# A change to a kernel

A Trainium2 kernel in raw Bass. Each change is traced through the code before it is run; then its result is given, and at the end why.

## The inputs

From the reference program:

~~~python
D_MODEL = 1024
BATCH = 1
SEQ = 512
DEPTH = 2
DEC_BATCH = 8
DEC_SEQ = 1
PAST_LEN = 4096
PAGE_SIZE = 128
N_MEM = 256
E_SSM = D_MODEL // 2
SSM_GROUP = 16
N_SSM_GROUPS = E_SSM // SSM_GROUP
SSM_STATE = 64
DT_MIN = 1e-3
DT_MAX = 1e-1
E_CONV = D_MODEL // 2
CONV_WIDTH = 31
E_XATT = D_MODEL // 2
N_XHEADS = 4
XHEAD_DIM = E_XATT // N_XHEADS
EPS = 1e-6
IN_SIZES = (E_SSM, E_SSM, 2 * E_CONV, E_CONV, E_XATT, E_XATT, D_MODEL, D_MODEL, D_MODEL)
IN_TOTAL = int(sum(IN_SIZES))
IN_SPLITS = [int(v) for v in np.cumsum(IN_SIZES)[:-1]]
kernel_name = "s5_conformer_memxattn_gated_hybrid_step"
~~~

The reference program's inputs, by name, type and shape:

~~~text
x_prompt: float32 [1, 512, 1024]
x_sample: float32 [8, 1, 1024]
mem_prompt: float32 [1, 256, 1024]
state_ssm_re: float32 [2, 8, 32, 64]
state_ssm_im: float32 [2, 8, 32, 64]
state_conv: float32 [2, 8, 30, 512]
cache_mem_k: float32 [2, 8, 256, 4, 128]
cache_mem_v: float32 [2, 8, 256, 4, 128]
norm_g: float32 [2, 1024]
w_in: float32 [2, 1024, 6656]
ssm_a_re: float32 [2, 32, 64]
ssm_a_im: float32 [2, 32, 64]
ssm_log_dt: float32 [2, 32]
ssm_b_re: float32 [2, 32, 64, 16]
ssm_b_im: float32 [2, 32, 64, 16]
ssm_c_re: float32 [2, 32, 16, 64]
ssm_c_im: float32 [2, 32, 16, 64]
ssm_d: float32 [2, 512]
w_glu: float32 [2, 512, 512]
b_glu: float32 [2, 512]
w_br_ssm: float32 [2, 512, 1024]
conv_w: float32 [2, 31, 512]
conv_b: float32 [2, 512]
conv_ln_g: float32 [2, 512]
conv_ln_b: float32 [2, 512]
w_br_conv: float32 [2, 512, 1024]
mem_norm_g: float32 [2, 1024]
w_k: float32 [2, 1024, 512]
w_v: float32 [2, 1024, 512]
w_br_xatt: float32 [2, 512, 1024]
w_out: float32 [2, 1024, 1024]
final_norm_g: float32 [1024]
~~~

## The kernel

This version passes the check below. Parts that the changes do not touch are left out, as marked.

~~~python
from contextlib import ExitStack
import concourse.bass as bass
from concourse import mybir
F32 = mybir.dt.float32
F32R = mybir.dt.float32r
ALU = mybir.AluOpType
ACT = mybir.ActivationFunctionType
AX = mybir.AxisListType
P = 128
D = 1024
SEQ = 512
LAYERS = 2
NB = 8
MEM = 256
KT = D // P
E = 512
ET = E // P
HEADS = 4
G, H, S = 32, 16, 64
Q = G // 2
QH = Q // 2
T = 8
C = SEQ // T
TAPS = 31
HC = 4 * C + 4
EPS = 1e-6
SCALE = P ** -0.5
# ... lines 28 to 34 stand in the diff
PI_BELOW = 3.1415925
ROUND = 12582912.0
class Steps:
    def __init__(self, eng, sem):
        self.eng, self.sem, self.n = eng, sem, 0
    def run(self, ins, behind=0):
        self.n += 1
        ins.then_inc(self.sem, 1)
        if behind < self.n:
            self.eng.wait_ge(self.sem, self.n - behind)
# ... lines 45 to 47 left out
def build(nc, x_prompt, x_sample, mem_prompt, state_ssm_re, state_ssm_im, state_conv, cache_mem_k,
          cache_mem_v, norm_g, w_in, ssm_a_re, ssm_a_im, ssm_log_dt, ssm_b_re, ssm_b_im, ssm_c_re,
          ssm_c_im, ssm_d, w_glu, b_glu, w_br_ssm, conv_w, conv_b, conv_ln_g, conv_ln_b, w_br_conv,
          mem_norm_g, w_k, w_v, w_br_xatt, w_out, final_norm_g, y_prompt, y_sample, ssm_re_p, ssm_im_p,
          conv_p, mem_k_p, mem_v_p, ssm_re_s, ssm_im_s, conv_s):
    ctx = ExitStack()
    def sb(name, shape, dt=F32):
        return ctx.enter_context(nc.sbuf_tensor(name, shape, dt))
    def sem(name):
        return ctx.enter_context(nc.semaphore(name))
    with ctx:
        xT = sb("xT", [P, KT, 2, HC])
        h_hi = sb("h_hi", [P, KT, 2, HC], F32R)
        h_lo = sb("h_lo", [P, KT, 2, HC], F32R)
        w_hi = sb("w_hi", [P, 2, KT * P], F32R)
        w_lo = sb("w_lo", [P, 2, KT * P], F32R)
        w_st = sb("w_st", [P, 2, KT * P])
        wd_at = nc.sbuf_base
        w_dir = sb("w_dir", [P, 2, 12 * P])
        q = sb("q", [P, ET, 2, HC])
        sg = sb("sg", [P, 2, 2, HC])
# ... lines 69 to 71 left out
        vec = sb("vec", [P, 88])
# ... lines 73 to 79 left out
        s0 = sb("s0", [P, 2, NB, Q])
# ... lines 81 to 90 left out
        r_at = nc.sbuf_base
        rlen = 13312
        rreg = sb("rreg", [P, rlen])
        assert v_at == z_at + 4 * 12 * 2 * HC
        def at(base, off, limit, name, shape, dt=F32):
            n = 1
            for d in shape[1:]:
                n *= d
            assert off + n <= limit, (name, off + n, limit)
            return nc.alloc_sbuf_tensor_at(name, shape, dt, offset=base + 4 * off)
        def zr(name, off, shape):
            return at(z_at, off, 12 * 2 * HC, name, shape)
        def ur(name, off, shape):
            return at(u_at, off, ET * 2 * HC, name, shape)
        def rr(name, off, shape):
            return at(r_at, off, rlen, name, shape)
        z = zr("z", 0, [P, 3, ET, 2, HC])
        m_hi = at(z_at, 0, 10**6, "m_hi", [P, KT, 2, HC], F32R)
        m_lo = at(z_at, KT * 2 * HC, 10**6, "m_lo", [P, KT, 2, HC], F32R)
# ... lines 110 to 121 left out
        cT = zr("cT", 1536, [P, 2, Q, H])
# ... lines 123 to 125 left out
        xsrow = rr("xsrow", 6144, [NB, D])
        memn0 = rr("memn0", 7168, [P, KT, MEM])
        memn = rr("memn", 4224, [P, KT, MEM])
        memg = rr("memg", 6272, [P, KT, MEM])
        kb = rr("kb", 0, [P, 4, 2, E])
        ktok = rr("ktok", 4096, [P, 2, E])
        ps = rr("ps", 4096, [32, MEM])
        pm = zr("pm", 5216, [P, 2, NB, 32])
        qrow = zr("qrow", 4608, [NB, E])
        qs = zr("qs", 5120, [P, HEADS, NB])
        qk = zr("qk", 5152, [P, 2, E])
        sK = zr("sK", 6176, [P, 2, NB * HEADS])
        vtok = rr("vtok", 5120, [P, 2, E])
        kT = rr("kT", 6144, [P, HEADS, MEM])
        pr = rr("pr", 7168, [P, 2, HEADS, MEM])
        oxs = rr("oxs", 7168, [32, E])
        pT = rr("pT", 9216, [P, HEADS, 2, SEQ])
        sq = rr("sq", 0, [P, KT, 2, HC])
        ht = rr("ht", 9216, [P, 2, 2, HC])
        rs = rr("rs", 10256, [P, 2, HC])
        U = rr("U", 0, [P, Q, 2, UC])
        wl = rr("wl", 2560, [P, QH, 2, 2 * S])
        V = rr("V", 4608, [P, 2, QH, T + 1, H])
        Mt = rr("Mt", 6912, [P, G // 2, T * H])
# ... lines 150 to 168 stand in the diff
        acc_ps = [ctx.enter_context(nc.psum_tensor(f"acc{i}", [P, 2, 512], F32)) for i in range(2)]
        mp = ctx.enter_context(nc.psum_tensor("mp", [P, 4, 512], F32))
        u_dram = nc.dram_tensor("u_scratch", (E, 2, HC), F32).ap()
        y_dram = nc.dram_tensor("y_scratch", (E, 2, HC), F32).ap()
        k_dram = nc.dram_tensor("k_scratch", (G, H, T * H), F32).ap()
        m_dram = nc.dram_tensor("m_scratch", (P, KT * MEM), F32).ap()
        w_loaded = [sem(f"w_loaded{i}") for i in range(2)]
        w_staged_free = sem("w_staged_free")
# ... lines 177 to 179 left out
        dve_steps = sem("dve_steps")
        act_steps = sem("act_steps")
        loop_steps = sem("loop_steps")
        sm = {n: sem(n) for n in """
            x_in mem_in consts x_tr x_ev mem_sq mem_var mem_rt mem_nrm mem_tr mem_ev mem_out fin_used
            fin_var fin_rt fin_y fin_tr fin_ev fin_out0 fin_out1 fin_out2 fin_out3 fin_out_s""".split()}
        entered = {e: sem(f"entered_{e}") for e in ("sp", "pe")}
        per = """
            dt_in=16 dt_wide=1 p_in=176 c_in=128 b_in=64 s_in=32 mg_in=16 sq_done=8 sq_used=1 var_done=1
            rstd_done=1 ht_done=8 hhi_done=8 h_done=1 par_tr=1 par_ev=1 c_tr=1 c_ev=1 s0_tr=1 s0_ev=1 memg_done=1
            kv_used=6 kv_ev=2 kT_tr=1 kT_ev=1 kv_out=32 q_ev=4 dt_exp=1 sin_arg=1 par_act=1 sc_done=4
            nb_done=4 exp_done=4 p_norm=4 pT_tr=4 pT_ev=4 pv_done=1 pv_ev=1 kb_in0=64 kb_in1=64 kb_in2=64 kb_in3=64
            qs_done=1 qrow_tr=1 qrow_ev=1 bc_done=8 kq_done=8 scs_done=1 nbs_done=1 exps_done=1 ps_norm=1 psT_tr=1 pm_ev=1 pvs_done=8
            oxs_ev=1 oxT_tr=1 ox_done=1 u_ev=4 u_out=16 U_clear=1 U_in=192 val_ev=8 v_done=4 v_last_done=4
            wt_done=2 w_tr=2 wl_ev=2 s_done=2 s_free=2 V_done=2 k_done=2 k_free=2 k_ev=2 k_out=32 m_clear=1
# ... lines 195 to 202 stand in the diff
        def wait(eng, l, name, value):
# ... lines 204 to 214 stand in the diff
        assert n == UNITS
        for d in (use, unit):
            d["vb"] -= 4
        def acc(i):
            return cv[:, i, 0, :, 0:HC]
# ... lines 220 to 225 left out
        def _(sp):
            xp = x_prompt[0].rearrange("(c i s) d -> s c i d", s=2, i=4)
            for s in range(2):
# ... lines 229 to 237 stand in the diff
                wo = w_out[l].rearrange("(k p) c -> p k c", p=P)
                def section(name, pairs, cols, first=0, src=win):
                    sp.sem_inc(entered["sp"], 1)
                    with sp.Fori(first, first + pairs) as it:
                        for k, col in enumerate(cols):
                            ring_load(src[:, :, bass.ds(col(it), P)], k, l * UNITS + unit[name] + it * 2 + k)
                def straight(c0):
                    return [lambda it, k=k: (it * 2 + k) * P + c0 for k in range(2)]
# ... lines 246 to 254 left out
                for r0, n, src in rows:
                    sp.dma_start(prow[r0:r0 + n, :], src).then_inc(sm["p_in"], 16)
                sp.dma_start(cwrow[:, :], conv_w[l].rearrange("k (i c) -> (k i) c", c=P)).then_inc(sm["p_in"], 16)
                sp.dma_start(drow[:, :], ssm_d[l].rearrange("(q x) -> q x", x=2 * H)).then_inc(sm["p_in"], 16)
                def kv_load(i):
                    src = (w_k, w_v)[i // 4][l].rearrange("(k p) c -> p k c", p=P)
                    if i >= 2:
                        if i - 2 == 3:
                            wait(sp, l, "acc_ready0", 1)
                        else:
                            wait(sp, l, "kv_used", i - 1 - (i > 5))
                    sp.dma_start(w_dir[:, i % 2, 0:2 * E].rearrange("p (k c) -> p k c", c=E),
                                 src[:, 2 * (i % 4):2 * (i % 4) + 2, :]).then_inc(d_loaded[i % 2], 16)
# ... lines 268 to 279 left out
                for ri, src in enumerate((state_ssm_re, state_ssm_im)):
                    sp.dma_start(srow[:, ri, :], src[l].rearrange("b (q e) p -> (b q) (e p)", e=2)).then_inc(sm["s_in"], 16)
# ... lines 282 to 296 left out
                wait(sp, l, "acc_ready1", 1)
# ... lines 298 to 314 left out
                sp.sem_inc(entered["sp"], 1)
# ... lines 316 to 336 left out
                section("za", 2, straight(E))
                toeplitz(1)
                section("zb", 1, straight(4 * E))
                sp.dma_start(conv_s[l, :, 0:TAPS - 2, :], state_conv[l, :, 1:TAPS - 1, :]).then_inc(sm["vo_out"], 16)
# ... lines 341 to 350 left out
                sp.dma_start(u[:, :, :, :].rearrange("p i a c -> p i (a c)"), y_dram.rearrange("(i p) a c -> p i (a c)", p=P)).then_inc(sm["y_in"], 16)
                section("zb", 1, straight(4 * E), first=1)
                wait(sp, l, "acc_done", 4)
# ... lines 354 to 393 stand in the diff
                wait(sp, l, "vo_out", 48)
                sp.sem_inc(entered["sp"], 1)
            yp = y_prompt[0].rearrange("(c i s) d -> s i c d", s=2, i=4)
# ... lines 397 to 406 left out
        def _(pool):
# ... lines 408 to 412 left out
            pool.sem_inc(w_staged_free, 2)
            with pool.Fori(0, LAYERS) as l:
                def low(slot, n):
                    pool.wait_ge(w_hi_done, n + 1)
                    pool.tensor_tensor(w_lo[:, slot, :], w_st[:, slot, :], w_hi[:, slot, :].bitcast(F32),
                                       ALU.subtract).then_inc(w_staged_free, 1)
                def pairs(name, first, count):
                    with pool.Fori(first, first + count) as it:
                        for k in range(2):
                            low(k, l * UNITS + unit[name] + it * 2 + k)
                def glu_v(i):
                    wait(pool, l, "val_ev", 2 * i + 2)
                    for a in range(2):
                        blk = vx[:, bass.ds(i, 1), 8 + 4 * a:12 + 4 * a, 4:4 + C].rearrange("p i b c -> p (i b) c")
                        pool.tensor_tensor(blk, blk, sg[:, i % 2, a, 0:4 * C].rearrange("p (b c) -> p b c", c=C), ALU.mult)
                    s = v_s[:, i, :].rearrange("p (a c) -> p a c", a=2)
                    pool.tensor_tensor(s, s, sg[:, i % 2, :, 4 * C:HC], ALU.mult).then_inc(sm["v_done"], 1)
                    wait(pool, l, "v_done", i + 1)
                    pool.sem_inc(sm["sg_free"], 1)
                pairs("v", 0, 2)
                glu_v(0)
                pairs("q", 0, 1)
                glu_v(1)
                pairs("q", 1, 1)
                pairs("u", 0, 2)
                pairs("vb", 2, 2)
                glu_v(2)
                pairs("zx", 0, 1)
                glu_v(3)
# ... lines 442 to 448 stand in the diff
            def transpose(out, in_, n):
                return pe.transpose(out, in_, ident[0:n, 0:n])
            pe.wait_ge(sm["consts"], 3)
# ... lines 452 to 472 left out
            with pe.Fori(0, LAYERS) as l:
                def split_product(pair, use_n, slot, n, hi, lo, tiles_done=None):
                    pe.wait_ge(w_staged_free, n + 3)
                    wait(pe, l, f"acc_free{pair}", use_n + 1)
                    for k in range(KT):
                        if tiles_done and k >= KT - 2:
                            wait(pe, l, tiles_done, k + 1)
                        for p, (w, x) in enumerate(((w_hi, hi), (w_lo, hi), (w_hi, lo))):
                            for a in range(2):
                                last = pe.matmul(acc_ps[pair][:, a, 0:HC], w[:, slot, k * P:(k + 1) * P], x[:, k, a, :],
                                                 start=(k == 0 and p == 0), stop=(k == KT - 1 and p == 2))
                    last.then_inc(acc_ready[pair], 1)
                def in_section(name, first, pairs):
                    pe.sem_inc(entered["pe"], 1)
# ... lines 487 to 501 left out
                for i in range(8):
                    wait(pe, l, f"d_loaded{i % 2}", 16 * (i // 2 + 1))
                    if i % 4 == 0:
                        wait(pe, l, f"acc_free{i // 4}", 1)
# ... lines 506 to 510 left out
                    if i % 4 == 3:
                        last.then_inc(acc_ready[i // 4], 1)
# ... lines 513 to 518 left out
                last.then_inc(sm["s0_tr"], 1)
# ... lines 520 to 523 left out
                last.then_inc(sm["c_tr"], 1)
# ... lines 525 to 527 left out
                wait(pe, l, "c_ev", 1)
# ... lines 529 to 532 left out
                last.then_inc(sm["kT_tr"], 1)
                in_section("v", 1, 1)
                in_section("q", 0, 2)
                def scores(i):
                    if i < 2:
                        wait(pe, l, "q_ev", 4)
                        wait(pe, l, "kT_ev", 1)
                        wait(pe, l, "s0_ev", 1)
                        if i:
                            wait(pe, l, "qrow_ev", 1)
                            pe.sem_inc(entered["pe"], 1)
# ... lines 544 to 585 left out
                pe.sem_inc(entered["pe"], 1)
# ... lines 587 to 596 left out
                pe.sem_inc(entered["pe"], 1)
# ... lines 598 to 608 left out
                pe.sem_inc(entered["pe"], 1)
# ... lines 610 to 627 left out
                def lag_matrices(f):
                    wait(pe, l, "V_done", f + 1)
                    wait(pe, l, *(("ox_done", 1), ("s_free", 2))[f])
                    pe.sem_inc(entered["pe"], 1)
# ... lines 632 to 678 left out
                in_section("zb", 0, 1)
                wait(pe, l, "acc_done", ET)
                wait(pe, l, "vs_ev", 1)
                for i in range(ET):
                    for a in range(2):
                        last = pe.matmul(mp[:, a, 0:HC], ones[:, :], acc(i)[:, a, :], start=(i == 0), stop=(i == ET - 1))
                last.then_inc(sm["mean_done"], 1)
                in_section("zb", 1, 1)
# ... lines 687 to 692 left out
                for g in range(2):
                    wait(pe, l, f"d_loaded{g}", 80)
                    for j in range(2):
                        wait(pe, l, f"acc_free{j}", use["glu"] // 2 + g + 1)
                        for k in range(ET):
                            for a in range(2):
                                last = pe.matmul(acc_ps[j][:, a, 0:HC], w_dir[:, g, k * 2 * P + j * P:k * 2 * P + (j + 1) * P],
# ... lines 700 to 720 stand in the diff
                    for k in range(2):
                        split_product(k, it + use["out"] // 2, k, l * UNITS + unit["out"] + it * 2 + k, m_hi, m_lo, "m_done")
            for k in range(KT):
# ... lines 724 to 742 left out
        def _(act):
# ... lines 744 to 767 left out
            with act.Fori(0, LAYERS) as l:
                def high(slot, loads):
                    act.wait_ge(w_loaded[slot], loads * 16)
                    act.copy(w_hi[:, slot, :], w_st[:, slot, :]).then_inc(w_hi_done, 1)
                def section(name, first, pairs, evac, bump=None):
                    with act.Fori(first, first + pairs) as it:
                        for k in range(2):
                            wait(act, l, f"acc_ready{k}", it + use[name] // 2 + 1)
                            high(k, l * (UNITS // 2) + unit[name] // 2 + it + 2)
                            evac(it, k)
                high(0, l * (UNITS // 2) + 1)
                high(1, l * (UNITS // 2) + 1)
                wait(act, l, "var_done", 1)
                act.activation(rs[:, :, :], rs[:, :, :], ACT.Sqrt).then_inc(sm["rstd_done"], 1)
                for k in range(KT):
                    wait(act, l, "ht_done", k + 1)
                    act.copy(h_hi[:, k, :, :], ht[:, k % 2, :, :]).then_inc(sm["hhi_done"], 1)
                wait(act, l, "par_ev", 1)
                act.activation(tiny[:, 0, :], vec[:, 64:80], ACT.Exp).then_inc(sm["dt_exp"], 1)
# ... lines 787 to 789 left out
                wait(act, l, "acc_ready0", 1)
                act.copy(ktok[:, :, :], acc_ps[0][:, :, :]).then_inc(sm["kv_ev"], 1)
                wait(act, l, "kv_ev", 1)
                act.sem_inc(acc_free[0], 1)
                wait(act, l, "acc_ready1", 1)
# ... lines 795 to 802 stand in the diff
                    act.copy(tile(q, it * 2 + k), acc_ps[k][:, :, 0:HC]).then_inc(acc_free[k], 1)
                def to_v(i):
                    name = "v" if i < 2 else "vb"
                    base = l * (UNITS // 2) + unit[name] // 2 + i + 2
                    wait(act, l, "acc_ready0", use[name] // 2 + i + 1)
                    high(0, base)
                    wait(act, l, "sg_free", i + 1)
                    act.activation(sg[:, i % 2, :, :], acc_ps[0][:, :, 0:HC], ACT.Sigmoid).then_inc(sm["val_ev"], 1)
                    wait(act, l, "val_ev", 2 * i + 1)
                    act.sem_inc(acc_free[0], 1)
                    wait(act, l, "acc_ready1", use[name] // 2 + i + 1)
                    high(1, base)
                    for a in range(2):
                        act.copy(vx[:, i, 8 + 4 * a:12 + 4 * a, 4:4 + C], acc_ps[1][:, a, 0:4 * C].rearrange("p (b c) -> p b c", c=C))
                    act.copy(v_s[:, i, :].rearrange("p (a c) -> p a c", a=2), acc_ps[1][:, :, 4 * C:HC]).then_inc(sm["val_ev"], 1)
# ... lines 818 to 823 stand in the diff
                act.sem_inc(sm["q_ev"], 4)
                def exps(i):
                    wait(act, l, "nb_done", i + 1)
                    if i >= 2:
                        wait(act, l, "pT_tr", i - 1)
                    for hd in range(HEADS):
                        last = act.activation(pr[:, i % 2, hd, :], mp[:, 2 * (i % 2) + hd // 2, (hd % 2) * MEM:(hd % 2 + 1) * MEM],
                                              ACT.Exp, bias=stat[:, 16 + 4 * i + hd:17 + 4 * i + hd], scale=SCALE,
                                              accum_out=stat[:, 32 + 4 * i + hd:33 + 4 * i + hd])
                    last.then_inc(sm["exp_done"], 1)
                def keep_probabilities(i):
                    wait(act, l, "pT_tr", i + 1)
                    act.copy(pT[:, :, :, i * P:(i + 1) * P],
# ... lines 837 to 839 left out
                act.copy(qrow[:, :], mp[0:NB, 2, :]).then_inc(sm["qrow_ev"], 1)
                exps(0)
                exps(1)
                wait(act, l, "s0_ev", 1)
                wait(act, l, "par_ev", 1)
                def to_u(it, k):
                    act.copy(tile(u, it * 2 + k), acc_ps[k][:, :, 0:HC]).then_inc(acc_free[k], 1)
# ... lines 847 to 852 left out
                wait(act, l, "acc_free1", use["u"] // 2 + 3)
# ... lines 854 to 857 left out
                act.copy(g3(q), mp[:, :, :].rearrange("p h (a c) -> p h a c", a=2)).then_inc(sm["pv_ev"], 1)
# ... lines 859 to 863 left out
                def to_z(x):
                    def evac(it, k):
                        act.activation(tile(z[:, x, :, :, :], it * 2 + k), acc_ps[k][:, :, 0:HC], ACT.Silu).then_inc(acc_free[k], 1)
# ... lines 867 to 869 left out
                act.copy(oxs[:, :], mp[0:32, 2, :]).then_inc(sm["oxs_ev"], 1)
                def turned_inputs(f):
                    wait(act, l, "w_tr", f + 1)
                    for ri in range(2):
                        last = act.copy(wl[:, :, :, ri * S:(ri + 1) * S].rearrange("p q e s -> p (q e) s"),
# ... lines 875 to 884 left out
                section("zx", 1, 1, to_z(2))
# ... lines 886 to 888 left out
                section("za", 0, 2, to_z(0))
                gelu_outputs(1)
                section("zb", 0, 1, to_z(1))
                for i in range(ET):
                    wait(act, l, "cent_done", i + 1)
                    act.activation(lsq(i), acc(i), ACT.Square).then_inc(sm["lsq_done"], 1)
                section("zb", 1, 1, to_z(1))
                wait(act, l, "lvar_done", 1)
                act.activation(lst[:, :, :], lst[:, :, :], ACT.Sqrt).then_inc(sm["lrstd_done"], 1)
# ... lines 898 to 920 stand in the diff
                with act.Fori(0, 3) as it:
                    for k in range(2):
                        wait(act, l, f"acc_ready{k}", it + use["out"] // 2 + 1)
                        high(k, l * (UNITS // 2) + unit["out"] // 2 + it + 2)
# ... lines 925 to 929 left out
            for i in range(4):
# ... lines 931 to 933 left out
                act.copy(yrow[:, i % 2, :], mp[:, 2 * (i % 2):2 * (i % 2) + 2, :].rearrange("p b c -> p (b c)")).then_inc(sm["fin_ev"], 1)
            act.wait_ge(sm["fin_tr"], 5)
            act.copy(ysr[:, :], mp[0:NB, 0:2, :].rearrange("p b c -> p (b c)")).then_inc(sm["fin_ev"], 1)
        @block.vector
        def _(dve):
            steps = Steps(dve, dve_steps)
            run = steps.run
            def tt(out, a, b, op, behind=0):
                run(dve.tensor_tensor(out, a, b, op), behind)
# ... lines 943 to 946 left out
            def cmul(dr, di, xr, xi, yr, yi, a, b):
                tt(a, xr, yr, ALU.mult)
                tt(b, xi, yi, ALU.mult)
                tt(b, a, b, ALU.subtract)
                tt(a, xr, yi, ALU.mult)
                tt(di, xi, yr, ALU.mult)
                tt(di, a, di, ALU.add)
                run(dve.tensor_copy(dr, b))
            dve.wait_ge(sm["mem_sq"], 1)
            ts(stat[:, 6:8], stat[:, 0:2], 1.0 / D, EPS, ALU.mult, ALU.add)
# ... lines 957 to 961 left out
            dve.wait_ge(sm["consts"], 3)
            tt(eye2[:, :], ident[0:2 * H, 0:H], ident[0:2 * H, H:2 * H], ALU.add)
            steps.clear()
# ... lines 965 to 970 stand in the diff
                dve.tensor_copy(prow[64:80, :].rearrange("q (e p) -> q e p", e=2),
                                dtrow[64:80, :].unsqueeze(2).to_broadcast([16, 2, S])).then_inc(sm["dt_wide"], 1)
                wait(dve, l, "par_tr", 1)
                run(dve.tensor_copy(vec[:, :], mp[:, 2, 0:88]))
                run(dve.tensor_copy(cw[:, :], mp[:, 2, P:P + TAPS * ET]))
# ... lines 976 to 978 left out
                for k in range(KT):
                    run(dve.tensor_scalar(memg[:, k, :], memn[:, k, :], vec[:, 56 + k:57 + k], None, ALU.mult))
                dve.sem_inc(sm["memg_done"], 1)
                wait(dve, l, "sq_used", 1)
                ts(rs[:, :, :], mp[:, 0:2, 0:HC], 1.0 / D, EPS, ALU.mult, ALU.add)
                dve.reciprocal(rs[:, :, :], rs[:, :, :]).then_inc(sm["var_done"], 1)
                wait(dve, l, "rstd_done", 1)
                def h_low(k):
                    wait(dve, l, "hhi_done", k + 1)
                    run(dve.tensor_tensor(h_lo[:, k, :, :], ht[:, k % 2, :, :], h_hi[:, k, :, :].bitcast(F32), ALU.subtract))
                for k in range(KT):
                    if k >= 2:
                        h_low(k - 2)
                    stt(ht[:, k % 2, :, :], xT[:, k, :, :], vec[:, 48 + k:49 + k], rs[:, :, :], ALU.mult, ALU.mult)
                    dve.sem_inc(sm["ht_done"], 1)
# ... lines 994 to 1005 stand in the diff
                tt(tiny[:, 2, :], aim, tiny[:, 0, :], ALU.mult)
                ts(tiny[:, 4, :], tiny[:, 2, :], 1.0 / TWO_PI, ROUND, ALU.mult, ALU.add)
                run(dve.tensor_scalar(tiny[:, 4, :], tiny[:, 4, :], ROUND, None, ALU.subtract))
                stt(tiny[:, 5, :], tiny[:, 4, :], -PI2_HI, tiny[:, 2, :], ALU.mult, ALU.add)
                stt(tiny[:, 5, :], tiny[:, 4, :], -PI2_MID, tiny[:, 5, :], ALU.mult, ALU.add)
                stt(tiny[:, 5, :], tiny[:, 4, :], -PI2_LO, tiny[:, 5, :], ALU.mult, ALU.add)
# ... lines 1012 to 1014 left out
                run(dve.tensor_scalar(tiny[:, 6, :], tiny[:, 6, :], TWO_PI / 4, None, ALU.add))
# ... lines 1016 to 1023 left out
                tt(tiny[:, 5, :], tiny[:, 5, :], tiny[:, 6, :], ALU.add)
                run(dve.reciprocal(tiny[:, 5, :], tiny[:, 5, :]))
                run(dve.tensor_scalar(tiny[:, 6, :], pw[:, 0, :, 1], 1.0, None, ALU.subtract))
                tt(tiny[:, 7, :], tiny[:, 6, :], are, ALU.mult)
                tt(tiny[:, 8, :], pw[:, 1, :, 1], aim, ALU.mult)
                tt(tiny[:, 7, :], tiny[:, 7, :], tiny[:, 8, :], ALU.add)
                tt(tiny[:, 9, :], tiny[:, 7, :], tiny[:, 5, :], ALU.mult)
                tt(tiny[:, 7, :], pw[:, 1, :, 1], are, ALU.mult)
# ... lines 1032 to 1037 stand in the diff
                    cmul(pw[:, 0, :, lo + 1:2 * lo + 1], pw[:, 1, :, lo + 1:2 * lo + 1], pw[:, 0, :, 1:lo + 1], pw[:, 1, :, 1:lo + 1],
                         pw[:, 0, :, lo:lo + 1].to_broadcast([P, Q, lo]), pw[:, 1, :, lo:lo + 1].to_broadcast([P, Q, lo]), a, b)
                run(dve.tensor_copy(lv[:, 0, :, :], pw[:, :, :, T]))
                for k in range(5):
# ... lines 1042 to 1057 left out
                def convolution(i, part):
# ... lines 1059 to 1064 left out
                    for k in (range(TAPS // 2) if part == 0 else range(TAPS // 2, TAPS)):
                        src = vx[:, i, 8 - k % 8:16 - k % 8, 4 - k // 8:4 - k // 8 + C]
# ... lines 1067 to 1100 left out
                def input_matrices(f):
# ... lines 1102 to 1113 left out
                    tt(o[0], o[0], ta, ALU.subtract, behind=1)
                    tt(o[1], o[1], tb, ALU.add)
                    dve.sem_inc(sm["wt_done"], 1)
                def output_matrices(f):
# ... lines 1118 to 1121 left out
                    c = [cT[:, i, qs, :].unsqueeze(2).to_broadcast([P, QH, T + 1, H]) for i in range(2)]
# ... lines 1123 to 1126 left out
                    tt(V[:, 1], p[0], c[1], ALU.mult, behind=1)
                    tt(tb, p[1], c[0], ALU.mult, behind=2)
                    tt(V[:, 0], V[:, 0], ta, ALU.subtract, behind=1)
# ... lines 1130 to 1135 stand in the diff
                    tt(qk[:, :, :], kb[:, b % 4, :, :], mp[:, b % 4, :].unsqueeze(1).to_broadcast([P, 2, E]), ALU.mult)
                    run(dve.tensor_reduce(sK[:, :, b * HEADS:(b + 1) * HEADS], qk[:, :, :].rearrange("p m (h d) -> p m h d", h=HEADS),
                                          op=ALU.add, axis=AX.X))
# ... lines 1139 to 1179 left out
                def scan(f):
                    qs = slice(f * QH, (f + 1) * QH)
                    def level(k, first, n):
                        d = 1 << k
                        dst = X[:, :, :, NB + 1 + first:XC:2 * d]
                        src = X[:, :, :, NB + 1 + first - d:XC - d:2 * d]
# ... lines 1186 to 1209 left out
                def keep_lags(f):
# ... lines 1211 to 1218 left out
                    tt(kt[:, :, 0:H], kt[:, :, 0:H], ta, ALU.add)
# ... lines 1220 to 1233 left out
                run(dve.tensor_copy(so[0:Q, 0:2, :].rearrange("p a c -> p (a c)"), mp[0:Q, 0, 0:2 * P]))
                run(dve.tensor_copy(so[:, 2:4, :].rearrange("p a c -> p (a c)"), mp[:, 0, 2 * P:4 * P]))
                dve.sem_inc(sm["sfin_ev"], 1)
                wait(dve, l, "st_tr", 1)
                for r in range(2):
                    run(dve.tensor_copy(cs[:, :, 4 * r:4 * r + 4, 0:TAPS - 1],
                                        mp[:, 1 + r, 0:480].rearrange("p (i b k) -> p i b k", i=ET, b=4)))
                for i in range(ET):
# ... lines 1242 to 1249 stand in the diff
                    run(dve.tensor_reduce(v_s[:, i, :], cst[:, :, :], op=ALU.add, axis=AX.X))
                    run(dve.tensor_scalar(cv[:, i, 0, :, 4 * C:HC], v_s[:, i, :].rearrange("p (a c) -> p a c", a=2),
                                          vec[:, 20 + i:21 + i], None, ALU.add))
                    dve.sem_inc(sm["acc_done"], 1)
                wait(dve, l, "mean_done", 1)
                for i in range(ET):
                    stt(acc(i), mp[:, 0:2, 0:HC], -1.0 / E, acc(i), ALU.mult, ALU.add)
                    dve.sem_inc(sm["cent_done"], 1)
                for i in range(ET):
                    if i == 0:
# ... lines 1260 to 1266 stand in the diff
                ts(lst[:, :, :], mp[:, 2:4, 0:HC], 1.0 / E, EPS, ALU.mult, ALU.add)
                dve.reciprocal(lst[:, :, :], lst[:, :, :]).then_inc(sm["lvar_done"], 1)
                wait(dve, l, "lrstd_done", 1)
                for i in range(ET):
                    stt(acc(i), acc(i), vec[:, 24 + i:25 + i], lst[:, :, :], ALU.mult, ALU.mult)
# ... lines 1272 to 1304 stand in the diff
                    for k in range(2):
                        wait(dve, l, f"acc_ready{k}", it + use["out"] // 2 + 1)
                        xj = xT[:, bass.ds(it * 2 + k, 1), :, :].rearrange("p j a c -> p (j a) c")
                        inner.run(dve.tensor_tensor(xj, acc_ps[k][:, :, 0:HC], xj, ALU.add))
                        dve.sem_inc(acc_free[k], 1)
                        dve.sem_inc(sm["x_sum"], 1)
                    inner.clear()
            dve.wait_ge(sm["fin_used"], 1)
            ts(rs[:, :, :], mp[:, 0:2, 0:HC], 1.0 / D, EPS, ALU.mult, ALU.add)
            dve.reciprocal(rs[:, :, :], rs[:, :, :]).then_inc(sm["fin_var"], 1)
            dve.wait_ge(sm["fin_rt"], 1)
            for k in range(KT):
                stt(xT[:, k, :, :], xT[:, k, :, :], vec[:, 80 + k:81 + k], rs[:, :, :], ALU.mult, ALU.mult)
# ... lines 1318 to 1320 left out
INS = ("x_prompt", "x_sample", "mem_prompt", "state_ssm_re", "state_ssm_im", "state_conv", "cache_mem_k",
       "cache_mem_v", "norm_g", "w_in", "ssm_a_re", "ssm_a_im", "ssm_log_dt", "ssm_b_re", "ssm_b_im", "ssm_c_re",
       "ssm_c_im", "ssm_d", "w_glu", "b_glu", "w_br_ssm", "conv_w", "conv_b", "conv_ln_g", "conv_ln_b",
       "w_br_conv", "mem_norm_g", "w_k", "w_v", "w_br_xatt", "w_out", "final_norm_g")
OUTS = ((1, SEQ, D), (NB, 1, D), (LAYERS, 1, G, S), (LAYERS, 1, G, S), (LAYERS, 1, TAPS - 1, E),
        (LAYERS, 1, MEM, HEADS, P), (LAYERS, 1, MEM, HEADS, P), (LAYERS, NB, G, S), (LAYERS, NB, G, S),
        (LAYERS, NB, TAPS - 1, E))
# ... lines 1328 to 1342 left out
~~~

## The check

Each version is built for the chip and then run in the instruction-level simulator with its race detector on. The run must end, and the outputs must be finite and agree with the reference within bounds. A version can fail by a data race, a semaphore race, a deadlock, NaN or inf, wrong values, a read of memory that it has not written, or a refusal by the build. The simulator fills memory that was never written with NaN and refuses most reads of bytes that still belong to an earlier tile.

## Change 1, to the kernel above

~~~diff
--- before.py
+++ after.py
@@ -28,7 +28,7 @@
 XC = NB + 1 + C
 UC = NB + C + NB
 YC = NB + C
-UNITS = 60
+UNITS = 72
 TWO_PI = 6.283185307179586
 PI2_HI, PI2_MID = 6.28125, 0.0019350051879882812
 PI2_LO = TWO_PI - PI2_HI - PI2_MID
@@ -150,19 +150,19 @@
         X = rr("X", 8960, [P, 2, QH, XC + NB])
         t1 = rr("t1", 10256, [P, QH * (T + 1) * H])
         t2 = rr("t2", 11408, [P, QH * (T + 1) * H])
-        br = rr("br", 0, [P, 3, ET, 2, HC])
+        br_hi = at(r_at, 0, rlen, "br_hi", [P, 3, ET, 2, HC], F32R)
+        br_lo = at(r_at, 3 * ET * 2 * HC, rlen, "br_lo", [P, 3, ET, 2, HC], F32R)
         cv = at(v_at, 0, 10**6, "cv", [P, ET, 2, 2, 2 * (C + 4) * 2])
         cs = rr("cs", 8320, [P, ET, NB, TAPS])
         cst = rr("cst", 9312, [P, NB, TAPS])
         crw = rr("crw", 9560, [120, 2, E])
-        lst = rr("lst", 11624, [P, 2, HC])
-        mj = rr("mj", 12144, [P, 2, HC])
+        lst = rr("lst", 12480, [P, 2, HC])
+        mj = ur("mj", 0, [P, 2, 2, HC])
+        tj = ur("tj", 2 * 2 * HC, [P, 2, HC])
         kt = at(wd_at, 0, 24 * P, "kt", [2 * H, QH, T * H])
         cacc = at(wd_at, 16 * P, 24 * P, "cacc", [P, 2, T, C])
-        so = rr("so", 12664, [P, 4, P])
-        nst = rr("nst", 11624, [32, E])
-        nss = rr("nss", 12144, [NB, E])
-        tj = rr("tj", 11624, [P, 2, HC])
+        so = at(wd_at, 8 * P, 12 * P, "so", [P, 4, P])
+        nrow = at(wd_at, 20 * P, 24 * P, "nrow", [64, E])
         yrow = rr("yrow", 4224, [P, 2, D])
         ysr = rr("ysr", 6272, [NB, D])
         xsc = rr("xsc", 7296, [P, KT, NB])
@@ -195,8 +195,8 @@
             m_in=256 x_done=2 y_done=2 y_ev=8 y_out=160 y_in=16 sn_done=1 sfin_tr=1 sfin_ev=1 sfin_out=64
             st_in=32 st_tr=1 st_ev=1 vs_tr=2 vs_ev=1 vo_out=48 acc_done=4 mean_done=1
             cent_done=4 lsq_done=4 lsq_used=1 lvar_done=1 lrstd_done=1 ln_done=4 ln_silu=4 br_b_done=4
-            br_x_done=1 glu_sg=4 br_a_done=4 gate_sg=24 sg_free=32 m_done=8 x_sum=8 z_ev=1 acc_ready0=45
-            acc_ready1=45 acc_free0=45 acc_free1=45 d_loaded0=272 d_loaded1=272""".split()
+            br_x_done=1 glu_sg=4 br_a_done=4 gate_sg=24 sg_free=32 m_done=8 x_sum=8 z_ev=1 b_ready=24 b_free=24 acc_ready0=33
+            acc_ready1=33 acc_free0=33 acc_free1=33 d_loaded0=80 d_loaded1=80""".split()
         per = {n: int(k) for n, k in (x.split("=") for x in per)}
         sm.update({n: sem(n) for n in per})
         acc_ready, acc_free, d_loaded = ([sm[f"{n}{i}"] for i in range(2)] for n in ("acc_ready", "acc_free", "d_loaded"))
@@ -204,11 +204,11 @@
             eng.wait_ge(sm[name], l * per[name] + value)
         use, n = {}, 0
         for name, k in (("kv", 2), ("v", 4), ("q", 4), ("u", 4), ("vb", 4), ("zx", 4), ("za", 4), ("zb", 4),
-                        ("glu", 4), ("gates", 48), ("out", 8)):
+                        ("glu", 4), ("gates", 24), ("out", 8)):
             use[name] = n
             n += k
         unit, n = {}, 0
-        for name, k in (("v", 4), ("q", 4), ("u", 4), ("vb", 4), ("zx", 4), ("za", 4), ("zb", 4), ("gates", 24),
+        for name, k in (("v", 4), ("q", 4), ("u", 4), ("vb", 4), ("zx", 4), ("za", 4), ("zb", 4), ("gates", 36),
                         ("out", 8)):
             unit[name] = n
             n += k
@@ -229,9 +229,9 @@
                 sp.dma_start(xrow[s * C:(s + 1) * C, :, :], xp[s]).then_inc(sm["x_in"], 16)
             sp.dma_start(xsrow[:, :], x_sample[:, 0, :]).then_inc(sm["x_in"], 16)
             sp.dma_start(mrow[:, :, :], mem_prompt[0].rearrange("(m p) d -> p m d", p=P)).then_inc(sm["mem_in"], 16)
-            def ring_load(src, slot, n):
+            def ring_load(src, slot, n, width=P):
                 sp.wait_ge(w_staged_free, n + 1)
-                sp.dma_start(w_st[:, slot, :].rearrange("p (k c) -> p k c", c=P), src).then_inc(w_loaded[slot], 16)
+                sp.dma_start(w_st[:, slot, :].rearrange("p (k c) -> p k c", c=width), src).then_inc(w_loaded[slot], 16)
             with sp.Fori(0, LAYERS) as l:
                 sp.dma_start(dtrow[64:80, :], ssm_log_dt[l].rearrange("(q e) -> q e", e=2)).then_inc(sm["dt_in"], 16)
                 win = w_in[l].rearrange("(k p) c -> p k c", p=P)
@@ -354,40 +354,23 @@
                 for g in range(2):
                     sp.dma_start(w_dir[:, g, 0:2 * E].rearrange("p (k c) -> p k c", c=2 * P),
                                  w_glu[l].rearrange("(k p) c -> p k c", p=P)[:, :, g * 2 * P:(g + 1) * 2 * P]).then_inc(d_loaded[g], 16)
-                branch_w = (w_br_ssm, w_br_conv, w_br_xatt)
-                def branch_load(it, jj):
-                    wait(sp, l, "acc_ready1", it * 6 + use["gates"] // 2 - 1 + jj)
-                    sp.sem_inc(entered["sp"], 1)
-                    for x in range(3):
-                        sp.dma_start(w_dir[:, jj, x * 4 * P:(x + 1) * 4 * P].rearrange("p (k c) -> p k c", c=P),
-                                     branch_w[x][l].rearrange("(k p) c -> p k c", p=P)[:, :, bass.ds((it * 2 + jj) * P, P)]).then_inc(d_loaded[jj], 16)
-                def gate_load(it, m):
-                    it, m = it + m // 6, m % 6
-                    ring_load(win[:, :, bass.ds(7 * E + (m % 3) * D + (it * 2 + m // 3) * P, P)], m % 2,
-                              l * UNITS + unit["gates"] + it * 6 + m)
-                gate_load(0, 0)
-                gate_load(0, 1)
                 wait(sp, l, "sfin_ev", 1)
                 sp.dma_start(ssm_re_p[l, 0].rearrange("(q e) p -> q (e p)", e=2), so[0:Q, 0, :]).then_inc(sm["sfin_out"], 16)
                 sp.dma_start(ssm_im_p[l, 0].rearrange("(q e) p -> q (e p)", e=2), so[0:Q, 1, :]).then_inc(sm["sfin_out"], 16)
                 sp.dma_start(ssm_re_s[l].rearrange("b (q e) p -> (b q) (e p)", e=2), so[:, 2, :]).then_inc(sm["sfin_out"], 16)
                 sp.dma_start(ssm_im_s[l].rearrange("b (q e) p -> (b q) (e p)", e=2), so[:, 3, :]).then_inc(sm["sfin_out"], 16)
                 wait(sp, l, "vs_ev", 1)
-                sp.dma_start(conv_p[l, 0], nst[2:32, :]).then_inc(sm["vo_out"], 16)
-                sp.dma_start(conv_s[l, :, TAPS - 2, :], nss[:, :]).then_inc(sm["vo_out"], 16)
-                with sp.Fori(0, 3) as it:
-                    branch_load(it, 0)
-                    gate_load(it, 2)
-                    gate_load(it, 3)
-                    branch_load(it, 1)
-                    for m in range(4, 8):
-                        gate_load(it, m)
-                branch_load(3, 0)
-                gate_load(3, 2)
-                gate_load(3, 3)
-                branch_load(3, 1)
-                gate_load(3, 4)
-                gate_load(3, 5)
+                sp.dma_start(conv_p[l, 0], nrow[2:32, :]).then_inc(sm["vo_out"], 16)
+                sp.dma_start(conv_s[l, :, TAPS - 2, :], nrow[32:32 + NB, :]).then_inc(sm["vo_out"], 16)
+                branch_w = (w_br_ssm, w_br_conv, w_br_xatt)
+                with sp.Fori(0, 2) as it:
+                    for m in range(18):
+                        x, j = m // 3 % 3, it * 4 + m // 9 * 2
+                        n = l * UNITS + unit["gates"] + it * 18 + m
+                        if m % 3 < 2:
+                            ring_load(win[:, :, bass.ds((j + m % 3) * P + 7 * E + x * D, P)], m % 2, n)
+                        else:
+                            ring_load(branch_w[x][l].rearrange("(k p) c -> p k c", p=P)[:, :, bass.ds(j * P, 2 * P)], m % 2, n, 2 * P)
                 section("out", 4, straight(0), src=wo)
                 wait(sp, l, "kv_out", 32)
                 wait(sp, l, "sfin_out", 64)
@@ -442,7 +425,7 @@
                 pairs("zx", 1, 1)
                 pairs("za", 0, 2)
                 pairs("zb", 0, 2)
-                pairs("gates", 0, 12)
+                pairs("gates", 0, 18)
                 pairs("out", 0, 4)
         @block.tensor
         def _(pe):
@@ -700,21 +683,23 @@
                                                  u[:, k, a, :], start=(k == 0), stop=(k == ET - 1))
                         last.then_inc(acc_ready[j], 1)
                 pe.sem_inc(entered["pe"], 1)
-                with pe.Fori(0, 4) as it:
-                    for jj in range(2):
-                        for x in range(3):
-                            m = jj * 3 + x
-                            un = it * 6 + use["gates"] // 2 + m
-                            split_product(0, un, m % 2, l * UNITS + unit["gates"] + it * 6 + m, h_hi, h_lo)
-                            if x == 0:
-                                wait(pe, l, f"d_loaded{jj}", it * 48 + 80 + 48)
-                            wait(pe, l, ("br_a_done", "br_b_done", "br_x_done")[x], (4, 4, 1)[x])
-                            wait(pe, l, "acc_free1", un + 1)
+                with pe.Fori(0, 2) as it:
+                    for m in range(18):
+                        x, n = m // 3 % 3, l * UNITS + unit["gates"] + it * 18 + m
+                        if m % 3 < 2:
+                            split_product(m % 3, it * 6 + use["gates"] // 2 + m // 3, m % 2, n, h_hi, h_lo)
+                            continue
+                        wait(pe, l, ("br_a_done", "br_b_done", "br_x_done")[x], (4, 4, 1)[x])
+                        pe.wait_ge(w_staged_free, n + 3)
+                        for jj in range(2):
+                            wait(pe, l, "b_free", it * 12 + m // 3 * 2 + jj + 1)
                             for k in range(ET):
-                                for a in range(2):
-                                    last = pe.matmul(acc_ps[1][:, a, 0:HC], w_dir[:, jj, (x * 4 + k) * P:(x * 4 + k + 1) * P],
-                                                     br[:, x, k, a, :], start=(k == 0), stop=(k == ET - 1))
-                            last.then_inc(acc_ready[1], 1)
+                                c0 = (k * 2 + jj) * P
+                                for p, (w, b) in enumerate(((w_hi, br_hi), (w_lo, br_hi), (w_hi, br_lo))):
+                                    for a in range(2):
+                                        last = pe.matmul(mp[:, 2 * jj + a, 0:HC], w[:, m % 2, c0:c0 + P], b[:, x, k, a, :],
+                                                         start=(k == 0 and p == 0), stop=(k == ET - 1 and p == 2))
+                            last.then_inc(sm["b_ready"], 1)
                 wait(pe, l, "m_done", 6)
                 pe.sem_inc(entered["pe"], 1)
                 with pe.Fori(0, 4) as it:
@@ -795,8 +780,6 @@
                 act.copy(vtok[:, :, :], acc_ps[1][:, :, :]).then_inc(sm["kv_ev"], 1)
                 wait(act, l, "kv_ev", 2)
                 act.sem_inc(acc_free[1], 1)
-                wait(act, l, "kT_tr", 1)
-                act.copy(kT[:, :, :].rearrange("p h m -> p (h m)"), mp[:, 2:4, :].rearrange("p b c -> p (b c)")).then_inc(sm["kT_ev"], 1)
                 def tile(ap, i):
                     return ap[:, bass.ds(i, 1), :, :].rearrange("p i a c -> p (i a) c")
                 def to_q(it, k):
@@ -818,6 +801,8 @@
                     wait(act, l, "val_ev", 2 * i + 2)
                     act.sem_inc(acc_free[1], 1)
                 to_v(0)
+                wait(act, l, "kT_tr", 1)
+                act.copy(kT[:, :, :].rearrange("p h m -> p (h m)"), mp[:, 2:4, :].rearrange("p b c -> p (b c)")).then_inc(sm["kT_ev"], 1)
                 to_v(1)
                 section("q", 0, 2, to_q)
                 wait(act, l, "acc_free1", use["u"] // 2 + 1)
@@ -898,23 +883,29 @@
                 wait(act, l, "acc_free1", use["glu"] // 2 + 1)
                 act.sem_inc(sm["z_ev"], 1)
                 for i in range(ET):
+                    wait(act, l, "ln_done", i + 1)
+                    act.activation(acc(i), acc(i), ACT.Silu, bias=vec[:, 28 + i:29 + i]).then_inc(sm["ln_silu"], 1)
+                for i in range(ET):
                     wait(act, l, f"acc_ready{i % 2}", use["glu"] // 2 + i // 2 + 1)
                     wait(act, l, "sg_free", 4 + i + 1)
                     act.activation(sg[:, i % 2, :, :], acc_ps[i % 2][:, :, 0:HC], ACT.Sigmoid,
                                    bias=vec[:, 16 + i:17 + i]).then_inc(sm["glu_sg"], 1)
                     wait(act, l, "glu_sg", i + 1)
                     act.sem_inc(acc_free[i % 2], 1)
-                for i in range(ET):
-                    wait(act, l, "ln_done", i + 1)
-                    act.activation(acc(i), acc(i), ACT.Silu, bias=vec[:, 28 + i:29 + i]).then_inc(sm["ln_silu"], 1)
-                with act.Fori(0, 4) as it:
-                    for m in range(6):
-                        wait(act, l, "acc_ready0", it * 6 + use["gates"] // 2 + m + 1)
-                        high(m % 2, l * (UNITS // 2) + unit["gates"] // 2 + it * 3 + m // 2 + 2)
-                        wait(act, l, "sg_free", it * 6 + 8 + m + 1)
-                        act.activation(sg[:, m % 2, :, :], acc_ps[0][:, :, 0:HC], ACT.Sigmoid).then_inc(sm["gate_sg"], 1)
-                        wait(act, l, "gate_sg", it * 6 + m + 1)
-                        act.sem_inc(acc_free[0], 1)
+                with act.Fori(0, 2) as it:
+                    for m in range(18):
+                        ahead = l * (UNITS // 2) + unit["gates"] // 2 + it * 9 + m // 2 + 2
+                        if m % 3 == 2:
+                            wait(act, l, "b_ready", it * 12 + m // 3 * 2 + 2)
+                            high(m % 2, ahead)
+                            continue
+                        wait(act, l, f"acc_ready{m % 3}", it * 6 + use["gates"] // 2 + m // 3 + 1)
+                        high(m % 2, ahead)
+                        g = m // 3 * 2 + m % 3
+                        wait(act, l, "sg_free", it * 12 + 8 + g + 1)
+                        act.activation(sg[:, m % 3, :, :], acc_ps[m % 3][:, :, 0:HC], ACT.Sigmoid).then_inc(sm["gate_sg"], 1)
+                        wait(act, l, "gate_sg", it * 12 + g + 1)
+                        act.sem_inc(acc_free[m % 3], 1)
                 def square(j):
                     wait(act, l, "x_sum", j + 1)
                     act.activation(tile(sq, j), tile(xT, j), ACT.Square).then_inc(sm["sq_done"], 1)
@@ -965,6 +956,7 @@
             for i in range(2):
                 dve.sem_inc(acc_free[i], 1)
             dve.sem_inc(sm["sg_free"], 2)
+            dve.sem_inc(sm["b_free"], 2)
             with dve.Fori(0, LAYERS) as l:
                 dve.sem_inc(layers_begun, 1)
                 wait(dve, l, "dt_in", 16)
@@ -994,12 +986,6 @@
                 h_low(KT - 2)
                 h_low(KT - 1)
                 dve.sem_inc(sm["h_done"], 1)
-                wait(dve, l, "s0_tr", 1)
-                dve.tensor_copy(s0[:, :, :, :].rearrange("p a b q -> p (a b q)"), mp[:, 0, 0:2 * P]).then_inc(sm["s0_ev"], 1)
-                wait(dve, l, "c_tr", 1)
-                dve.tensor_copy(cT[:, :, :, :].rearrange("p a q h -> p (a q h)"), mp[:, 3, :]).then_inc(sm["c_ev"], 1)
-                wait(dve, l, "s0_ev", 1)
-                wait(dve, l, "c_ev", 1)
                 are, aim = vec[:, 0:16], vec[:, 32:48]
                 wait(dve, l, "dt_exp", 1)
                 tt(tiny[:, 1, :], are, tiny[:, 0, :], ALU.mult)
@@ -1032,6 +1018,12 @@
                 tt(tiny[:, 8, :], tiny[:, 6, :], aim, ALU.mult)
                 tt(tiny[:, 7, :], tiny[:, 7, :], tiny[:, 8, :], ALU.subtract)
                 tt(tiny[:, 10, :], tiny[:, 7, :], tiny[:, 5, :], ALU.mult)
+                wait(dve, l, "s0_tr", 1)
+                dve.tensor_copy(s0[:, :, :, :].rearrange("p a b q -> p (a b q)"), mp[:, 0, 0:2 * P]).then_inc(sm["s0_ev"], 1)
+                wait(dve, l, "c_tr", 1)
+                dve.tensor_copy(cT[:, :, :, :].rearrange("p a q h -> p (a q h)"), mp[:, 3, :]).then_inc(sm["c_ev"], 1)
+                wait(dve, l, "s0_ev", 1)
+                wait(dve, l, "c_ev", 1)
                 for lo in (1, 2, 4):
                     a = tiny[:, 0:lo, :].rearrange("p k q -> p q k")
                     b = tiny[:, 4:4 + lo, :].rearrange("p k q -> p q k")
@@ -1130,6 +1122,9 @@
                     stt(V[:, 1].rearrange("p q s h -> p (q s h)"), V[:, 1].rearrange("p q s h -> p (q s h)"), -1.0, t2[:, :],
                         ALU.mult, ALU.subtract)
                     dve.sem_inc(sm["V_done"], 1)
+                def split(value, x, i):
+                    run(dve.tensor_copy(br_hi[:, x, i, :, :], value))
+                    run(dve.tensor_tensor(br_lo[:, x, i, :, :], value, br_hi[:, x, i, :, :].bitcast(F32), ALU.subtract))
                 for b in range(NB):
                     wait(dve, l, f"kb_in{b % 4}", 16 * (b // 4 + 1))
                     wait(dve, l, "bc_done", b + 1)
@@ -1242,8 +1237,8 @@
                     run(dve.tensor_copy(cs[:, i, :, TAPS - 1], v_s[:, i, :]))
                 dve.sem_inc(sm["st_ev"], 1)
                 wait(dve, l, "vs_tr", 2)
-                run(dve.tensor_copy(nst[:, :], mp[0:32, 3, :]))
-                run(dve.tensor_copy(nss[:, :], mp[0:NB, 0, :]))
+                run(dve.tensor_copy(nrow[0:32, :], mp[0:32, 3, :]))
+                run(dve.tensor_copy(nrow[32:32 + NB, :], mp[0:NB, 0, :]))
                 dve.sem_inc(sm["vs_ev"], 1)
                 for i in range(ET):
                     tt(cst[:, :, :], cs[:, i, :, :], taps[:, i, :].unsqueeze(1).to_broadcast([P, NB, TAPS]), ALU.mult)
@@ -1260,7 +1255,8 @@
                         wait(dve, l, "acc_free1", use["za"] // 2 + 1)
                         wait(dve, l, "y_ev", 8)
                         wait(dve, l, "y_out", 160)
-                    tt(br[:, 2, i, :, :], q[:, i, :, :], z[:, 2, i, :, :], ALU.mult)
+                    tt(q[:, i, :, :], q[:, i, :, :], z[:, 2, i, :, :], ALU.mult)
+                    split(q[:, i, :, :], 2, i)
                 dve.sem_inc(sm["br_x_done"], 1)
                 wait(dve, l, "lsq_used", 1)
                 wait(dve, l, "vo_out", 48)
@@ -1272,33 +1268,36 @@
                     dve.sem_inc(sm["ln_done"], 1)
                 wait(dve, l, "z_ev", 1)
                 for i in range(ET):
+                    wait(dve, l, "ln_silu", i + 1)
+                    tt(acc(i), acc(i), z[:, 1, i, :, :], ALU.mult)
+                    split(acc(i), 1, i)
+                    dve.sem_inc(sm["br_b_done"], 1)
+                for i in range(ET):
                     wait(dve, l, "glu_sg", i + 1)
-                    tt(br[:, 0, i, :, :], u[:, i, :, :], sg[:, i % 2, :, :], ALU.mult)
+                    tt(z[:, 0, i, :, :], z[:, 0, i, :, :], sg[:, i % 2, :, :], ALU.mult)
                     dve.sem_inc(sm["sg_free"], 1)
-                    tt(br[:, 0, i, :, :], br[:, 0, i, :, :], z[:, 0, i, :, :], ALU.mult)
+                    tt(z[:, 0, i, :, :], z[:, 0, i, :, :], u[:, i, :, :], ALU.mult)
+                    split(z[:, 0, i, :, :], 0, i)
                     dve.sem_inc(sm["br_a_done"], 1)
-                for i in range(ET):
-                    wait(dve, l, "ln_silu", i + 1)
-                    tt(br[:, 1, i, :, :], acc(i), z[:, 1, i, :, :], ALU.mult)
-                    dve.sem_inc(sm["br_b_done"], 1)
                 steps.clear()
-                with dve.Fori(0, 4) as it:
+                with dve.Fori(0, 2) as it:
                     inner = Steps(dve, loop_steps)
-                    for jj in range(2):
-                        for x in range(3):
-                            m = jj * 3 + x
-                            wait(dve, l, "acc_ready1", it * 6 + use["gates"] // 2 + m + 1)
-                            wait(dve, l, "gate_sg", it * 6 + m + 1)
-                            inner.run(dve.tensor_tensor((mj if x == 0 else tj)[:, :, :], acc_ps[1][:, :, 0:HC], sg[:, m % 2, :, :], ALU.mult))
-                            dve.sem_inc(acc_free[1], 1)
-                            dve.sem_inc(sm["sg_free"], 1)
-                            if x:
-                                inner.run(dve.tensor_tensor(mj[:, :, :], mj[:, :, :], tj[:, :, :], ALU.add))
-                        j = it * 2 + jj
-                        hi, lo = (t[:, bass.ds(j, 1), :, :].rearrange("p j a c -> p (j a) c") for t in (m_hi, m_lo))
-                        inner.run(dve.tensor_copy(hi, mj[:, :, :]))
-                        inner.run(dve.tensor_tensor(lo, mj[:, :, :], hi.bitcast(F32), ALU.subtract))
-                        dve.sem_inc(sm["m_done"], 1)
+                    for g in range(12):
+                        x, jj, n = g // 2 % 3, g % 2, it * 12 + g + 1
+                        mine = mj[:, jj, :, :]
+                        wait(dve, l, "b_ready", n)
+                        wait(dve, l, "gate_sg", n)
+                        inner.run(dve.tensor_tensor(mine if x == 0 else tj[:, :, :], mp[:, 2 * jj:2 * jj + 2, 0:HC], sg[:, jj, :, :], ALU.mult))
+                        dve.sem_inc(sm["b_free"], 1)
+                        dve.sem_inc(sm["sg_free"], 1)
+                        if x:
+                            inner.run(dve.tensor_tensor(mine, mine, tj[:, :, :], ALU.add))
+                        if x == 2:
+                            j = it * 4 + g // 6 * 2 + jj
+                            hi, lo = (t[:, bass.ds(j, 1), :, :].rearrange("p j a c -> p (j a) c") for t in (m_hi, m_lo))
+                            inner.run(dve.tensor_copy(hi, mine))
+                            inner.run(dve.tensor_tensor(lo, mine, hi.bitcast(F32), ALU.subtract))
+                            dve.sem_inc(sm["m_done"], 1)
                     inner.clear()
                 with dve.Fori(0, 4) as it:
                     inner = Steps(dve, loop_steps)
~~~

### Trace

1. The hunks, in the diff's order.
 - UNITS 60→72.
 - `br` becomes F32R `br_hi`/`br_lo`; `lst`, `mj`, `tj`, `so` move; `nst`/`nss` become `nrow`.
 - `b_ready`, `b_free` are new; the acc and `d_loaded` counts change.
 - The `use`/`unit` sizes of gates change.
 - `ring_load` gains `width`. SP loses `branch_load`/`gate_load` and gains a two-trip loop of 18 loads.
 - Pool: 18 gate pairs.
 - PE: branch products go to `mp` with split weights.
 - ACT: the kT copy follows `to_v(0)`; Silu precedes the GLU; there is a new gate loop.
 - DVE: `b_free` starts at 2, the s0/cT copies move, `split` is added, products are in place, the gate loop is new.

2. Counts. `unit`: seven sections of 4 give gates=28, and 28+36+8=72, so the assert holds. `use`: kv 2 + seven 4s + glu 4 = 34, +24 = 58, +8 = 66, so 33 per pair, matching `acc_ready0=33` and `acc_free0=33`. `d_loaded`: kv 4×16 + glu 16 = 80, as PE's glu wait has it. `b_ready`: 12 per trip, 24. `sg_free`: 4+4+24=32. `vb` is still shifted by 4 in both dicts. All agree.

3. Space. HC=260, ET·2·HC=2080. `br_hi` is 0..6240, `br_lo` 6240..12480, `lst` 12480..13000, within rlen 13312. `mj` is 1040 words and `tj` ends at 1560, below 2080. In `w_dir` (3072 words): `so` 1024..1536, `nrow` 2560..3072. The glu loads cover 0..1024 and 1536..2560, so they miss both.

4. Does `br_lo` land on live data? Part x=2 (10400..12480) meets the end of `crw` (9560..10584); DVE has passed `wait(dve, l, "st_tr", 1)`, so PE's transposes are over. It also meets t1/t2, made on DVE. Parts 0 and 1 meet Mt (to 8960), X, `cs` and `cst`; DVE waits for `y_ev` 8 before the first split, and ACT's evacuation follows PE's products from Mt and X. `cs`/`cst` are DVE's own and finished by `acc_done`. The old position of `lst` lies in `br_lo`, but `lst` has moved. Closed by the `y_ev` and `st_tr` waits.

5. Who overwrites br in the next layer? DVE's `ht`, `rs` and `memg` follow `b_ready`, which PE raises after reading br. ACT's `sq` follows `x_sum`, after the out products. SP's last out load waits on `w_staged_free`, hence on Pool's low half, on ACT's `high`, and on a PE product past the branches. All three engines are ordered.

6. Do `so` and `nrow` collide with `kt` (0..2048) or `cacc` (2048..3072)? `nrow` lies in `cacc`; the convolution is DVE's, and no convolution call is printed between the `nrow` copies and `acc_done`. `so` lies in the second half of `kt`, read by the k_out DMA. The Toeplitz load of `k_dram` must follow that DMA, and PE's y product follows the load; whether the `sfin_tr` transposes come after that product is in left-out lines (632 to 678, 1220 to 1233). The printed lines show no fault, but this stays the least covered place. At the layer's end SP waits `sfin_out` 64 and `vo_out` 48 before `w_dir` is reloaded.

7. The ring. PE waits `w_staged_free` n+3: 2 initial plus n+1 lows. SP waits n+1, so the low of n−2 is done before its staging slot is reused. ACT's `high(m % 2, ahead)`: at it=0, m=0, gates//2=14, ahead 16; unit 30 in slot 0 is load 30//2+1=16. At it=1, m=17: 14+9+8+2=33; unit 28+35+2=65 gives 65//2+1=33, the second out unit. Branch units refresh w_hi only after `b_ready` has both jj, so PE has finished the slot. Pool's low follows `w_hi_done`, in unit order. Good.

8. Branch shape. `branch_w` viewed `(k p) c` has k=4 and 256 columns: 1024 words, with width 2P. PE reads `c0 = (k * 2 + jj) * P`, the same layout. Gate column: 7E + x·D + (j+m%3)·P; DVE's j is it·4 + g//6·2 + jj. For it=1, m=15..17: x=2, j=6; g=10,11 give x=2, j=6,7. Equal.

9. `b_free` and banks. Use v waits l·24+v+1, with 2 initial: v=0 waits 1, v=2 waits 3 (one free by DVE), v=23 waits 24. Slot jj owns banks 2jj and 2jj+1, and DVE frees after `inner.run` waits for completion. Could the first write meet the LN reads of mp? PE waits `br_a_done` 4, after DVE's `lst` and mean reads. The Trainium skill's PSUM page keeps engines apart by bank; one jj is read while the other's banks are written. `start` opens one group per bank.

10. Gates on ACT. First trip: m=0 waits `acc_ready0` 17+1, `sg_free` 9, of 2+8 available; m=1 waits 10; m=3 (g=2) waits 11, needing DVE's first product, which needs `b_ready` 1 from m=2, issued by PE before m=3. Last: it=1, m=16, g=11: 12+8+11+1=32, of 34 finally. No cycle.

11. A cycle from later gate loads? ACT's zb section 1 calls `high` on gate units 0 and 1, now loaded after SP's `sfin_ev` and `vs_ev`. DVE raises both before `acc_done` 4, which SP already waited for. No new edge blocks.

12. Silu before GLU: DVE raises `ln_done` four times before `z_ev`, then waits `ln_silu`, then `glu_sg`. ACT raises `z_ev`, does Silu, then GLU: the same order. `z[:, 0]` is complete by `z_ev`. `q`, `acc` and `z` are changed in place by DVE alone, with waits. mj/tj over u: all four `glu_sg` show that PE has read u, and DVE has read it itself.

13. Moved s0/cT copies: PE's `c_ev` wait now follows DVE's parameter work, which needs `dt_exp` and ACT's sine. ACT issues Exp before the kv waits; three left-out lines follow there, consistent with the sine. Nothing printed makes that depend on `c_ev`. kT after `to_v(0)`: PE has `in_section("v", 1, 1)` after the kT transposes, so the first v pair lies before them, in left-out lines; `to_v(0)` then needs no kT.

14. Legality. One PSUM input per DVE product; `split` writes F32R by copy and subtract, as m_hi/m_lo do. `nrow[32:40]` starts at a quadrant. Matmul outputs are 260 words, within a bank.

15. No printed line gives a failure. The riskiest new access is `so` over `kt`, with its order partly unseen; the riskiest fully visible one is `br_lo` over Mt and crw, closed by `y_ev` 8 and `st_tr`. The forecast is a pass.

Verdict before the run: it passes the check (chance of passing: 77 in 100).

### Result

The version passed the check.

## Why change 1 passed

A near version failed with a data race:

~~~text
RaceCondition: Single-core race (core 0)
WRITE(u_53) without proper synchronization with prior op READ(u_53) which is PE instruction #1810, but this WRITE is only synchronized with PE instructions through #1793.
Prior Instruction I-3421 :  PE Matmult wait:S[acc_free1]>=R[PE_tmp_3409] out=[dt.float32@acc1_set:[[1024, 128], [1, 260]]] in=[dt.float32@u_53_set:[[2080, 128], [1, 260]], dt.float32@w_dir_set+1664:[[3072, 128], [1, 128]]] start_tensor_calc=True stop_tensor_calc=False tile_size=(128, 128) tile_position=(0, 0) 
[cut]
~~~

From that version to this one:

~~~diff
--- before.py
+++ after.py
@@ -1275,8 +1275,8 @@
                 for i in range(ET):
                     wait(dve, l, "glu_sg", i + 1)
-                    tt(u[:, i, :, :], u[:, i, :, :], sg[:, i % 2, :, :], ALU.mult)
+                    tt(z[:, 0, i, :, :], z[:, 0, i, :, :], sg[:, i % 2, :, :], ALU.mult)
                     dve.sem_inc(sm["sg_free"], 1)
-                    tt(u[:, i, :, :], u[:, i, :, :], z[:, 0, i, :, :], ALU.mult)
-                    split(u[:, i, :, :], 0, i)
+                    tt(z[:, 0, i, :, :], z[:, 0, i, :, :], u[:, i, :, :], ALU.mult)
+                    split(z[:, 0, i, :, :], 0, i)
                     dve.sem_inc(sm["br_a_done"], 1)
                 steps.clear()
~~~

GLU output i is a product over all of u: PE reads `u[:, k, a, :]` for every k, for each of four outputs. `glu_sg` i+1 shows only that outputs 0 to i are finished, so after the first of them u is still being read.

The line that holds is `tt(z[:, 0, i, :, :], z[:, 0, i, :, :], sg[:, i % 2, :, :], ALU.mult)`. It writes z, which no GLU product reads; ACT filled it before `z_ev`, and in this loop DVE only reads u.

The near version wrote `u[:, i, :, :]` there. Its message names a PE read of u at offset 0 (k=0, a=0), with weights at `w_dir_set+1664`. That is 1536+128, so g=1, j=1: the last output. Eight matmuls make an output, so #1810 lies 17 after #1793, which fits a write ordered only behind output 0. Of the in-place products only the two of i=0 write the words that this matmul reads; the printed part of the message does not name the write.

`mj` and `tj` also overwrite u, at words 0 to 1560, but only after DVE has waited for `glu_sg` 4, which stands behind all four products.

The rule comes from the code and the message: a signal for one output does not free an operand that later outputs read.

On a chip. No chip run of this version is shown, and a pass in the simulator leaves that open.

The trace in hindsight. The forecast was right. Step 12 decided it: z is changed in place by DVE alone, and "all four `glu_sg` show that PE has read u" before `mj` and `tj` overwrite it. It did not set out the per-output hazard that the near version met, and step 15 ranked `br_lo` and `so` higher.

Step 6 is false where it gives `kt` as 0..2048 and puts `so` in its second half. `kt` is `[2 * H, QH, T * H]`, and 8·128 is 1024 words, so it ends at 1024, where `so` begins. The two do not overlap, so the "`so` over `kt`" that step 15 calls the riskiest new access does not exist.

In step 12, "by DVE alone" is false for `acc`: ACT's Silu also rewrites `acc(i)` in place, ordered by `ln_done` and `ln_silu`. For z it holds.

Steps 4 and 13 rested partly on left-out lines: the evacuation behind `y_ev`, the place of the first v pair. The simulator's pass settles these doubts for the checker only.

To carry over. When a product is moved in place onto a matmul operand, check that the wait before the write covers every output that reads that operand, not only the output just finished.
